# A change to a kernel

A Trainium2 kernel in raw Bass. Each change is traced through the code before it is run; then its result is given, and at the end why.

## The inputs

From the reference program:

~~~python
D_MODEL = 1024
BATCH = 1
SEQ = 1024
DEPTH = 1
HEAD_DIM = 64
N_SWA_HEADS = 8
N_SWA_KV = 2
WINDOW = 128
BLOCK = 128
N_DSA_HEADS = 4
N_IDX_HEADS = 4
IDX_DIM = 64
TOPK_MAX = 256
N_MEM_HEADS = 4
MEM_LEN = 256
N_BRANCH = 3
D_FF = 4 * D_MODEL
ROPE_THETA = 10000.0
EPS = 1e-6
SWA_WIDTH = N_SWA_HEADS * HEAD_DIM
SWA_KV_WIDTH = N_SWA_KV * HEAD_DIM
DSA_WIDTH = N_DSA_HEADS * HEAD_DIM
MEM_WIDTH = N_MEM_HEADS * HEAD_DIM
IN_SPLITS = (SWA_WIDTH, SWA_KV_WIDTH, SWA_KV_WIDTH,
             DSA_WIDTH, HEAD_DIM, HEAD_DIM,
             N_IDX_HEADS * IDX_DIM, IDX_DIM, N_IDX_HEADS,
             MEM_WIDTH, N_BRANCH * D_MODEL)
D_IN = sum(IN_SPLITS)
D_MIX = D_MODEL
D_MLSTM = D_MIX // 2
D_POOL = D_MIX - D_MLSTM
N_MLSTM_HEADS = 4
HEAD_DIM_2 = D_MLSTM // N_MLSTM_HEADS
POOL_WINDOWS = (2, 4, 8, 16)
N_POOL_GROUPS = len(POOL_WINDOWS)
POOL_GROUP_DIM = D_POOL // N_POOL_GROUPS
N_DIRS = 2
N_GATE_COLS = N_DIRS * 2 * N_MLSTM_HEADS
D_FF_2 = 4 * D_MODEL
CHUNK = 128
def setup_inputs(seed=0):
    out = dict(first_inputs(seed))
    for name, value in second_inputs(seed + 1).items():
        if name != "x":
            out[name + "_2"] = value
    return out
def setup_inputs(seed=0):
    import zlib
    import numpy as np
    out = dict(_drawn_inputs(seed))
    spreads = {}
    factors = {'g_mix': 5.251,
     'b_gate': 8.0,
     'sinks': 33.816,
     'g_mem': 8.0,
     'g_mlp': 2.777,
     'b_igate_2': 41.58,
     'g_head_2': 5.01}
    for name, (base, spread) in spreads.items():
        noise = np.random.default_rng([zlib.crc32(name.encode()), seed]).standard_normal(out[name].shape)
        drawn = base * np.exp(spread * noise) if base else spread * noise
        out[name] = __import__('jax').numpy.asarray(drawn.astype(out[name].dtype))
    for name, factor in factors.items():
        out[name] = (out[name] * factor).astype(out[name].dtype)
    return out
~~~

## The kernel

This version passes the check below. Parts that the changes do not touch are left out, as marked.

~~~python
import numpy as np
import concourse.bass as bass
from concourse import mybir
from collections import namedtuple
from contextlib import ExitStack
def build(nc, a, out):
    f32, f32r, i32 = mybir.dt.float32, mybir.dt.float32r, mybir.dt.int32
    ALU = mybir.AluOpType
    ACT = mybir.ActivationFunctionType
    AX = mybir.AxisListType
    ds = bass.ds
    P = 128
    S, D = 1024, 1024
    NT = S // P
    HALF = 512
# ... lines 16 to 39 left out
    with ctx:
        BASE = (nc.sbuf_base + 31) // 32 * 32
        def at(name, shape, dt, offset):
            return nc.alloc_sbuf_tensor_at(name, shape, dt, offset=BASE + offset)
        CH = 8 * 512 * 4
# ... lines 45 to 47 left out
        RAW0 = 4 * CH
# ... lines 49 to 65 left out
        ident = misc("ident", [P, P])
        cols = misc("cols", [P, P])
# ... lines 68 to 78 left out
        modc = misc("modc", [P, 48])
# ... lines 80 to 88 left out
        amod = misc("amod", [P, 16])
# ... lines 90 to 95 left out
        c_gmix, c_gmem, c_bgate, c_gmlp, c_gmix2, c_gffn2, c_ghead, c_pool, c_c = \
# ... lines 97 to 155 left out
        xn = at("xn", [P, NT, D], f32, s1)
# ... lines 157 to 161 left out
                  at(f"wq{p}_lo", [P, 4, P], f32r, 2 * CH + 4096 * (p - 1) + 2048)) for p in range(1, 8)}
        wt = [at(f"wsum{i}", [P, 4, P], f32, 2 * CH + 28672 + 2048 * i) for i in range(2)]
# ... lines 164 to 170 stand in the diff
        kept_b = [at("kept_b0", [P, 8, HALF], f32, s3), at("kept_b1", [P, 8, HALF], f32, 8192)]
        gained_sum = [at(f"gained_sum{j}", [P, HALF], f32, 40960 + 2048 * j) for j in range(4)]
        RING = (s3 + 16384, s1, s1 + 16384)
        ra_hi, ra_lo, rb_hi, rb_lo = [[at(f"ring_{n}{i}", [P, 2, HALF], f32r, o + 4096 * j) for i, o in enumerate(RING)]
                                      for j, n in enumerate(("a_hi", "a_lo", "b_hi", "b_lo"))]
        a_raw = [at(f"a_raw{i}", [P, 2, HALF], f32, o) for i, o in enumerate((0, 4096, RAW0, RAW0 + 4096))]
        b_raw = [at(f"b_raw{i}", [P, 2, HALF], f32, 24576 + 4096 * i) for i in range(4)]
# ... lines 178 to 209 left out
        yT = [act_pair("yT0", s2), act_pair("yT1", s3)]
        ybe = [at(f"yb_early_{n}", [P, 4, HALF], f32r, 8192 * i) for i, n in enumerate(("hi", "lo"))]
        bank = [ctx.enter_context(nc.psum_tensor(f"bank{i}", [P, 512], f32)) for i in range(8)]
        XB = bank[4:]
# ... lines 214 to 221 left out
        n_ss, n_v, n_sq, n_xn, n_tr, n_hi, n_lo = [sem("norm_" + n) for n in
# ... lines 223 to 270 left out
        w_s, wq_hi, wq_lo, made, c_add, c_rl, c_sq = [Late(s, 24) for s in (at_sc, at_s, at_mx, at_ex, at_pv, at_oh, at_ol)]
        sn = [Late(s, 24) for s in (at_p, at_tr, at_pt)]
        h_s, f_tr, h_f, h_hi, h_lo, ht_d, ht_p = [Late(s, 24) for s in (r_ab, r_q, r_tr, r_ev, is_sc, is_r, is_s)]
# ... lines 274 to 279 left out
        def wide(w, row, tiles=4):
# ... lines 281 to 303 left out
        C_V, C_G, C_O, C_U, C_K, C_QH, C_OUT2 = 15, 16, 17, 18, 19, 20, 21
        GV, GOO, GU, GQ, GO2 = 140, 152, 160, 176, 184
# ... lines 306 to 308 left out
        SEQ = [(1, 0)]
# ... lines 310 to 314 left out
        NP = len(SEQ)
        SPLIT = [v for v in SEQ if v[1] == 0] + [(p, u + 1) for p, u in SEQ if u + 1 < NU]
        WAT = {v: i + 1 for i, v in enumerate(SPLIT)}
# ... lines 318 to 373 left out
        def _(sp):
# ... lines 375 to 430 left out
            def local_gate(j):
                if j >= 4:
                    sp.wait_ge(l_part, j - 3)
                sp.dma_start(late[:, 2 + j % 4, :], gates_d[j * P:(j + 1) * P, HALF:S]).then_inc(lo_in[j % 4], 16)
# ... lines 435 to 468 left out
            def ff_loads(k, raw_after, x0, win, wout):
                units = win.rearrange("(k p) (u f) -> u p k f", p=P, f=256)
                rows = wout.rearrange("(v e g p) n -> v g p e n", e=2, g=2, p=P)
                def ada_load(q):
                    if q >= 2:
                        sp.wait_ge(ada_s, q - 1)
                    n, kk = q // 8, q % 8
                    sp.dma_start(adab[q % 2][:, :], a["w_ada_2"][0][kk * P:(kk + 1) * P, n * 512:(n + 1) * 512])\
                        .then_inc(ada_in[q % 2], 16)
                def unit(u):
                    sp.dma_start(ru[u % 2][:, :, :], units[u]).then_inc(u_in[u % 2].sem, 16)
                sp.wait_ge(w_lo, 8 * raw_after)
                unit(0)
# ... lines 482 to 491 stand in the diff
                    ada_load(1)
                for m, (p, u) in enumerate(SEQ):
# ... lines 494 to 498 left out
                    if p == 3 and u + 1 < NU:
                        hidden_out(k, u, False)
                        if u + 3 < NU:
                            sp.wait_ge(wq_lo.sem, wq_lo.base + NP * k + WAT[3, u + 1])
                            unit(u + 3)
                def a_load(s):
                    p, v = STEPS[s]
                    if s == 0:
                        sp.wait_ge(wq_lo.sem, wq_lo.base + NP * (k + 1))
# ... lines 508 to 513 left out
                def b_load(s):
# ... lines 515 to 517 left out
                    if s in (0, 4):
                        sp.wait_ge(made.sem, made.base + NP * k + AT[1 if s == 0 else 2, NU - 1])
                    if s == 8:
                        sp.wait_ge(c_add.sem, c_add.base + 48 * (k + 1))
                    if s in (10, 24):
                        sp.wait_ge(made.sem, made.base + NP * (k + 1))
# ... lines 524 to 530 left out
                for s in range(NS):
# ... lines 532 to 536 left out
                    if 3 <= s < 11:
                        if s == 3:
                            sp.wait_ge(made.sem, made.base + NP * (k + 1))
# ... lines 540 to 557 left out
            sp.wait_ge(n_xn, 26)
# ... lines 559 to 574 left out
            sp.wait_ge(group_done, GO2)
# ... lines 576 to 619 left out
        def _(pool):
            nc.gpsimd.memset(ident[:, :], 0.0).then_inc(ident_made, 1)
# ... lines 622 to 674 left out
            def split_lo(c, par):
                for p in range(8):
                    pool.wait_ge(w_hi, 8 * c + p + 1)
                    nc.gpsimd.tensor_tensor(W[par][1][:, p, :], raw[:, p % NRAW, :], W[par][0][:, p, :].bitcast(f32),
                                            ALU.subtract).then_inc(w_lo, 1)
# ... lines 680 to 695 left out
            def unit_sums(k, u, fourth=False):
# ... lines 697 to 699 left out
                if fourth:
                    pool.wait_ge(wq_lo.sem, wq_lo.base + NP * k + WAT[2, u])
                    nc.gpsimd.tensor_tensor(a12, a12, wt[1][:, :, :], ALU.subtract).then_inc(w_s.sem, 1)
                    return
                pool.wait_ge(u_in[u % 2].sem, u_in[u % 2].base + 16 * (8 * k + u // 2 + 1))
                if u:
                    pool.wait_ge(wq_lo.sem, wq_lo.base + NP * k + WAT[7, u - 1])
                nc.gpsimd.tensor_tensor(wt[0][:, :, :], a11, a21, ALU.subtract).then_inc(w_s.sem, 1)
# ... lines 708 to 710 left out
                nc.gpsimd.tensor_tensor(wt[1][:, :, :], a21, a11, ALU.subtract).then_inc(w_s.sem, 1)
                pool.wait_ge(w_s.sem, w_s.base + n + 3)
            def hidden_sums(k, u):
# ... lines 714 to 716 left out
                nc.gpsimd.tensor_tensor(x[:, T_S3, :], x[:, T_A11, :], x[:, T_A21, :], ALU.subtract).then_inc(h_s.sem, 1)
                nc.gpsimd.tensor_tensor(x[:, T_S1, :], x[:, T_A21, :], x[:, T_A22, :], ALU.add).then_inc(h_s.sem, 1)
                pool.wait_ge(h_s.sem, h_s.base + n + 2)
                nc.gpsimd.tensor_tensor(x[:, T_S2, :], x[:, T_S1, :], x[:, T_A11, :], ALU.subtract).then_inc(h_s.sem, 1)
                pool.wait_ge(h_s.sem, h_s.base + n + 3)
                nc.gpsimd.tensor_tensor(x[:, T_S4, :], x[:, T_A12, :], x[:, T_S2, :], ALU.subtract).then_inc(h_s.sem, 1)
            def ff_sums(k):
                pool.wait_ge(group_done, (GO2 if k else GO) + 8)
                unit_sums(k, 0)
                unit_sums(k, 0, True)
# ... lines 727 to 743 stand in the diff
                        hidden_sums(k, u - 1)
                    if u + 1 < NU:
# ... lines 746 to 749 left out
            def ff_b_sums(k):
                for p in (5, 6, 7, 4):
                    for v in range(8):
# ... lines 753 to 759 left out
                        nc.gpsimd.tensor_tensor(o, x, y, ALU.subtract).then_inc(b_s.sem, 1)
# ... lines 761 to 786 left out
            with nc.allow_non_contiguous_dma(reason="two rows of the modulation, from columns"):
                for k in (16, 40):
                    pool.dma_start(mod_d[k:k + 8, :].rearrange("k p -> p k"), modc[:, k:k + 8]).then_inc(mod_out, 16)
            for g in range(4):
                for h in range(2):
                    pool.wait_ge(p_lo, 2 * g + h + 1)
                    for d, o in ((yh_d, yb[g % 2][0]), (yl_d, yb[g % 2][1])):
                        pool.dma_start(d[g * P:(g + 1) * P, h * HALF:(h + 1) * HALF], o[:, :].bitcast(f32)).then_inc(p_out, 16)
            pool.wait_ge(group_done, GO2)
# ... lines 796 to 817 left out
            pool.wait_ge(made.sem, made.base + NP * 2)
# ... lines 819 to 822 left out
        def _(act):
            A_ = nc.scalar.activation
            def split_hi(c, par, used, pieces=range(8)):
                for p in pieces:
# ... lines 827 to 831 left out
                    A_(W[par][0][:, k, 0:n], raw[:, p % NRAW, 0:n], ACT.Copy).then_inc(w_hi, 1)
# ... lines 833 to 839 left out
            def norm_hi(n0, groups):
                for n, (dst, gain, w) in enumerate(groups):
                    act.wait_ge(n_tr, n0 + n + 1)
                    A_(dst, XB[(n0 + n) % 4][:, 0:w], ACT.Copy, scale=cols[:, gain:gain + 1]).then_inc(n_hi, 1)
# ... lines 844 to 854 left out
            for g in range(4):
                act.wait_ge(group_done, g + 1)
                A_(k_mT[:, g, :] if g < 2 else v_m[:, g - 2, :], bank[g % 4][:, 0:256], ACT.Copy).then_inc(group_free, 1)
            act.wait_ge(tab_r, 1)
            A_(sinT[:, :, 0:32], red[:, :, :], ACT.Sin).then_inc(tab_s, 1)
            A_(ang[:, :, :], red[:, :, :], ACT.Sin, scale=0.5).then_inc(tab_s, 1)
            def rope_evac(r, kind, t):
# ... lines 862 to 864 left out
                if kind == 0:
                    A_(q_sT[:, :, ts], x, ACT.Copy, scale=0.125).then_inc(r_ev, 1)
                elif kind == 1:
                    A_(k_sT[:, :, ts], x[:, 0:2, :], ACT.Copy)
                    A_(q_dT[:, :, ts], x[:, 2:4, :], ACT.Copy, scale=0.125).then_inc(r_ev, 1)
# ... lines 870 to 896 left out
            def att_oh(u):
# ... lines 898 to 900 left out
                A_(oh[u % 2][:, :], bank[2 + u % 2][:, 0:256], ACT.Copy).then_inc(at_oh, 1)
            def attend(u0, u1):
                for u in range(u0, u1 + 2):
# ... lines 904 to 909 left out
                    if u1 == NSWA and u % 4 == 1 and u > 1:
                        n = u // 4 - 1
                        act.wait_ge(qm_mm, n + 1)
                        A_(q_mT[:, 4 * (n // 2) + 2 * (n % 2):4 * (n // 2) + 2 * (n % 2) + 2, :],
                           XB[n % 2][:, :].rearrange("p (k q) -> p k q", q=256), ACT.Copy, scale=0.125).then_inc(qm_ev, 1)
# ... lines 915 to 926 left out
            A_(cact[:, :], cols[:, c_c:c_c + 8], ACT.Exp, scale=-1.0).then_inc(ada_e, 1)
# ... lines 928 to 968 left out
            def negated(b):
                act.wait_ge(sel_done, b - 1)
                n = (b + 1) * P
                A_(isc[b][:, 0:n], isc[b][:, 0:n], ACT.Copy, scale=-BIG).then_inc(sel_neg, 1)
            def dsa_exp(u):
# ... lines 974 to 976 left out
                A_(pd[u % 4][:, 0:n], pd[u % 4][:, 0:n], ACT.Exp, bias=nm[:, 0, c], accum_out=rs[:, 0, c]).then_inc(d_ex, 1)
            def dsa_pt(u):
                b, h = DSA[u]
                for j in range(b // 4 + 1):
# ... lines 981 to 985 left out
                    A_(ptd[i % 6][:, 0:m * P], bank[turn_bank(i)][:, 0:m * P], ACT.Copy).then_inc(d_pt, 1)
# ... lines 987 to 997 left out
            for v in range(18):
# ... lines 999 to 1010 left out
                if v >= 3 and v % 2 == 1:
# ... lines 1012 to 1015 left out
                    A_(oT[b // 4][0][:, 4:6, (b % 4) * P:(b % 4 + 1) * P],
                       bank[2][:, 0:256].rearrange("p (c q) -> p c q", q=P), ACT.Copy).then_inc(d_oh, 1)
            for n in range(16):
# ... lines 1019 to 1025 left out
                A_(mT[h][0][:, j, :], late[:, 2 * (j % 3), :] if h else stage[n % 2][:, 0, :], ACT.Copy).then_inc(st_hi, 1)
            split_hi(C_OUT + 1, 0, GO)
            def unit_hi(k, p, u):
# ... lines 1029 to 1032 left out
                if u:
                    act.wait_ge(made.sem, made.base + NP * k + AT[p, u - 1])
                A_(wq[p][0][:, :, :], unit_operand(p, u), ACT.Copy).then_inc(wq_hi.sem, 1)
# ... lines 1036 to 1043 left out
                A_(junk[:, :], xs[:, t, :], ACT.Square, accum_out=ss[:, t:t + 1]).then_inc(n_ss, 1)
            def roots(j, h):
                act.wait_ge(n_v, 3 + j)
# ... lines 1047 to 1078 stand in the diff
                        A_(hq[p][0][:, j, :], ft[i][:, j, :], ACT.Copy).then_inc(h_hi.sem, 1)
            def part_kept(k, u, i):
                p = (1, 6, 7)[i]
                act.wait_ge(made.sem, made.base + NP * k + AT[p, u])
                if u:
                    act.wait_ge(c_add.sem, c_add.base + 48 * k + 3 * u - (2, 0, 1)[i])
                elif i == 0:
                    act.wait_ge(xr_out.sem, xr_out.base + 128 * (k + 1))
                A_(snap_of(u, i), bank[u % 2][:, :], ACT.Copy).then_inc(sn[i].sem, 1)
            def squared(k, u, i):
                x = stage_of(u)[:, i, :]
                if i == T_A12:
                    act.wait_ge(made.sem, made.base + NP * k + AT[4, u])
# ... lines 1092 to 1141 left out
            def step_hi(k, s):
                p, v = STEPS[s]
                if s < 3:
                    act.wait_ge(made.sem, made.base + NP * k + AT[(6, 5, 7)[s], NU - 1])
# ... lines 1146 to 1148 left out
                A_(ra_hi[s % 3][:, :, :], a_raw[raw_slot(s)][:, :, :], ACT.Copy).then_inc(a_hi.sem, 1)
# ... lines 1150 to 1153 left out
                A_(rb_hi[s % 3][:, :, :], b_source(s), ACT.Copy).then_inc(b_hi.sem, 1)
# ... lines 1155 to 1157 left out
            def norm_mod_hi(n0, m0, a0, b0, tiles):
                for n in tiles:
# ... lines 1160 to 1168 left out
                    A_(h2[h][0][:, k, :], x, ACT.Copy).then_inc(n_hi, 1)
# ... lines 1170 to 1178 left out
            def value_out(t):
                g = V_AT[t]
                act.wait_ge(group_done, g + 1)
                A_(vx[:, t, :, 0:P], bank[g % 4][:, :].rearrange("p (h e) -> p h e", e=P), ACT.Copy).then_inc(group_free, 1)
            def gates_out(n):
                g = G_AT[n]
                act.wait_ge(group_done, g + 1)
                A_(grow[:, 256 * n:256 * n + 256], bank[g % 4][0:16, 0:256], ACT.Copy).then_inc(group_free, 1)
# ... lines 1187 to 1198 left out
            for n in range(8):
# ... lines 1200 to 1207 left out
                if n == 3:
# ... lines 1209 to 1211 left out
                    A_(rtmp0[:, :], rtmp0[:, :], ACT.Ln, bias=1.0).then_inc(l_l, 1)
# ... lines 1213 to 1219 left out
            for g in range(4):
                for h in range(2):
# ... lines 1222 to 1224 left out
                    A_(up[:, 8 + 512 * h:520 + 512 * h], bank[h][:, :], ACT.Copy).then_inc(group_free, 1)
# ... lines 1226 to 1233 left out
                for h in range(2):
                    act.wait_ge(group_done, GU + 4 * g + 2 + h + 1)
                    A_(khT[:, g, h * 512:(h + 1) * 512], bank[2 + h][:, :], ACT.Copy).then_inc(group_free, 1)
# ... lines 1237 to 1239 left out
                for h in range(2):
# ... lines 1241 to 1248 left out
                    A_(x, x, ACT.Copy, scale=cols[:, c_pool + g:c_pool + g + 1]).then_inc(p_hi, 1)
                    act.wait_ge(p_hi, 2 * n + 1)
                    A_(yb[g % 2][0][:, :], x, ACT.Copy).then_inc(p_hi, 1)
# ... lines 1252 to 1255 left out
            for c in range(8):
                act.wait_ge(k_tr, c + 1)
                A_(kn[c][:, :], XB[2 + c % 2][:, :], ACT.Copy).then_inc(k_n, 1)
# ... lines 1259 to 1299 left out
            for n in range(8):
                act.wait_ge(y_v2, n + 1)
                A_(yT[n // 4][0][:, n % 4, :], yv[:, n % 2, :], ACT.Copy).then_inc(y_hi, 1)
# ... lines 1303 to 1309 left out
            for t in range(4, 8):
                A_(xs[:, t, :], xs[:, t, :], ACT.Copy, scale=rst[:, 0, t:t + 1]).then_inc(n_mod, 1)
        @block.vector
        def _(dve):
# ... lines 1314 to 1319 left out
            def split_lo(c, par, pieces=range(8)):
                for p in pieces:
# ... lines 1322 to 1324 left out
                    tt(W[par][1][:, k, 0:n], raw[:, p % NRAW, 0:n], W[par][0][:, k, 0:n].bitcast(f32),
                       ALU.subtract).then_inc(w_lo, 1)
# ... lines 1327 to 1335 left out
            def norm_lo(n0, groups):
                for n, (hi, lo, gain, w) in enumerate(groups):
                    dve.wait_ge(n_hi, n0 + n + 1)
                    stt(lo, XB[(n0 + n) % 4][:, 0:w], cols[:, gain:gain + 1], hi.bitcast(f32), ALU.mult,
                        ALU.subtract).then_inc(n_lo, 1)
# ... lines 1341 to 1420 left out
            def att_lo(u):
                dve.wait_ge(at_oh, u + 1)
                tt(ol[u % 2][:, :], bank[2 + u % 2][:, 0:256], oh[u % 2][:, :].bitcast(f32), ALU.subtract).then_inc(at_ol, 1)
# ... lines 1424 to 1536 left out
            def select(b):
# ... lines 1538 to 1542 left out
                stt(s_, s_, t_, rel[:, 0:n], ALU.is_le, ALU.subtract).then_inc(sel_done, 1)
# ... lines 1544 to 1596 left out
            for v in range(19):
# ... lines 1598 to 1603 left out
                if v >= 4 and v % 2 == 0:
# ... lines 1605 to 1607 left out
                    tt(oT[b // 4][1][:, 4:6, q], bank[2][:, 0:256].rearrange("p (c q) -> p c q", q=P),
                       oT[b // 4][0][:, 4:6, q].bitcast(f32), ALU.subtract).then_inc(d_ol, 1)
            def merged_lo(n):
# ... lines 1611 to 1613 left out
                tt(mT[h][1][:, j, :], G, mT[h][0][:, j, :].bitcast(f32), ALU.subtract).then_inc(st_lo, 1)
# ... lines 1615 to 1653 left out
            def half_rows(h):
                for t in range(4 * h, 4 * h + 4):
                    tsc(xn[:, t, :], xs[:, t, :], rst[:, 0, t:t + 1], None, ALU.mult).then_inc(n_xn, 1)
            def unit_lo(k, p, u):
                dve.wait_ge(wq_hi.sem, wq_hi.base + NP * k + WAT[p, u])
                tt(wq[p][1][:, :, :], unit_operand(p, u), wq[p][0][:, :, :].bitcast(f32), ALU.subtract).then_inc(wq_lo.sem, 1)
            def first_unit_lo(k):
# ... lines 1661 to 1666 stand in the diff
                else:
                    first_unit_lo(0)
                for t in range(NT):
                    if c == 0 and t == 0:
                        dve.wait_ge(xs_in[0], 16 * 5)
# ... lines 1672 to 1677 stand in the diff
                    if c == 1:
                        dve.wait_ge(group_free, g + 1)
                        dve.sem_inc(x_add, 1)
# ... lines 1681 to 1686 stand in the diff
                x, q = stage_of(u)[:, i, :], 16 * k + u + 1
                p, b, j = {T_A11: (2, 2, 0), T_A22: (7, 3, 2), T_A21: (3, 3, 1)}[i]
                dve.wait_ge(made.sem, made.base + NP * k + AT[p, u])
# ... lines 1690 to 1695 left out
            def scale_columns(i, g, sc):
                x = amod[:, 8 * i:8 * i + 8]
                link(tsc(x, modc[:, sc:sc + 8], 1.0, None, ALU.add))
                link(tt(x, x, cols[:, g:g + 8], ALU.mult))
            def late_modulation(n):
# ... lines 1701 to 1703 left out
                for kk in range(8):
                    r = 8 * n + kk
                    x = late_w[LATE_BUF[r]][:, :]
                    dve.wait_ge(late_in[LATE_BUF[r]].sem, late_in[LATE_BUF[r]].base + 16 * LATE_NO[r])
                    if kk == 0:
                        l = tsc(o, x, cact[:, 0:1], None, ALU.mult)
                    else:
                        l = stt(o, x, cact[:, kk:kk + 1], o, ALU.mult, ALU.add)
                    l.then_inc(ada_s, 1)
                    dve.wait_ge(ada_s, r + 1)
            def late_columns(n):
                dve.wait_ge(ada_mm, max(n + 1, ADA_N + 3))
                tt(modc[:, 4 * n:4 * n + 4], XB[1][:, 4 * n:4 * n + 4], cols[:, c_ada + 4 * n:c_ada + 4 * n + 4], ALU.add)\
                    .then_inc(ada_ok, 1)
                dve.wait_ge(ada_ok, n - 5)
            def modulation(r):
                n, kk = r // 8, r % 8
                x = adab[r % 2][:, :]
                dve.wait_ge(ada_in[r % 2], 16 * (r // 2 + 1))
                if kk == 0:
# ... lines 1724 to 1726 left out
                else:
                    l = stt(adac[:, :], x, cact[:, kk:kk + 1], adac[:, :], ALU.mult, ALU.add)
# ... lines 1729 to 1761 stand in the diff
                else:
                    dve.wait_ge(st_done.sem, st_done.base + NS * k + 8 * o + 8)
# ... lines 1764 to 1780 left out
            def ff(k, beside):
# ... lines 1782 to 1797 left out
                if k == 0:
                    dve.wait_ge(ada_mm, ADA_N)
                    tt(modc[:, 0:28], bank[4][:, 0:28], cols[:, c_ada:c_ada + 28], ALU.add).then_inc(ada_ok, 1)
# ... lines 1801 to 1811 left out
            def step_lo(k, s):
# ... lines 1813 to 1817 left out
                tt(rb_lo[r][:, :, :], b_source(s), rb_hi[r][:, :, :].bitcast(f32), ALU.subtract).then_inc(b_lo.sem, 1)
            def norm_first_half(s):
# ... lines 1820 to 1826 left out
                for t in {52: (0, 1), 53: (2, 3)}.get(s, ()):
                    tsc(xq[:, t, :], xs[:, t, :], rst[:, 0, t:t + 1], None, ALU.mult).then_inc(n_xn, 1)
# ... lines 1829 to 1834 left out
            def gained(t, g0, gain):
                stt(xs[:, t, :], xs[:, t, :], rst[:, 0, t:t + 1], gain[:, :], ALU.mult, ALU.mult).then_inc(x_gain, 1)
                dve.wait_ge(x_gain, g0 + t + 1)
            def norm_mod_lo(n0, tiles):
                for n in tiles:
                    h, k = n // 8, n % 8
                    if n % 2 == 0:
                        x = XB[(n0 + n + 1) % 4][:, :]
                        dve.wait_ge(n_tr, n0 + n + 2)
                        tsc(x, x, amod[:, k + 1:k + 2], modc[:, k + 1:k + 2], ALU.mult, ALU.add).then_inc(n_mod2, 1)
# ... lines 1845 to 1912 left out
            tt(ec[:, 3, :, :], mp, cl, ALU.subtract).then_inc(l_ce, 1)
            for g in range(4):
# ... lines 1915 to 1936 left out
                for h in range(2):
                    m = 2 * g + h
                    dve.wait_ge(p_hi, 2 * m + 2)
                    tt(yb[g % 2][1][:, :], XB[m % 2][:, :], yb[g % 2][0][:, :].bitcast(f32), ALU.subtract).then_inc(p_lo, 1)
# ... lines 1941 to 2006 left out
            def y_value(n):
# ... lines 2008 to 2011 left out
                stt(yv[:, n % 2, :], XB[n % 4][:, :], cols[:, c_ghead + n % 4:c_ghead + n % 4 + 1], sg[:, n % 2, :],
                    ALU.mult, ALU.mult).then_inc(y_v2, 1)
            def y_low(n):
                dve.wait_ge(y_hi, n + 1)
                tt(yT[n // 4][1][:, n % 4, :], yv[:, n % 2, :], yT[n // 4][0][:, n % 4, :].bitcast(f32), ALU.subtract)\
# ... lines 2017 to 2026 left out
            for c in range(2):
                if c == 1:
# ... lines 2029 to 2034 stand in the diff
                    x, b = xs[:, t, 512 * c:512 * c + 512], bank[g % 4][:, :]
                    tt(b, b, rowv[:, 512 * c:512 * c + 512], ALU.mult).then_inc(gt_x, 1)
# ... lines 2037 to 2040 left out
                    if c == 0 and t < 4:
                        split_lo(C_OUT2 + 1, 0, (2 * t, 2 * t + 1))
# ... lines 2043 to 2048 stand in the diff
            evict(1, 6)
            half_rstd(9, 1)
# ... lines 2051 to 2055 left out
        def _(pe):
# ... lines 2057 to 2066 left out
            def group(g, b, width, pairs, rows=P, need=None):
                if not (isinstance(g, int) and g < 4):
                    pe.wait_ge(group_free, g - 3)
                product(bank[b][0:rows, 0:width], pairs, need).then_inc(group_done, 1)
# ... lines 2071 to 2086 left out
            nc.tensor.transpose(XB[0][:, P:P + NT], posf[:, :], ident[0:NT, 0:NT]).then_inc(cols_tr, 1)
# ... lines 2088 to 2267 left out
            def dsa_transposes(u):
                b, h = DSA[u]
                pe.wait_ge(d_p, u + 1)
                for j in range(b + 1):
# ... lines 2272 to 2274 left out
                    elif j % 4 == 0 and i >= 2:
                        pe.wait_ge(d_pt, i - (1 if i < RING3 + 2 else 2))
                    l = nc.tensor.transpose(bank[turn_bank(i)][:, (j % 4) * P:(j % 4 + 1) * P],
                                            pd[u % 4][:, j * P:(j + 1) * P], ident[:, :])
                    if j % 4 == 3 or j == b:
                        l.then_inc(d_tr, 1)
            def dsa_out(v):
# ... lines 2282 to 2285 left out
                for j in range(b + 1):
                    for e in range(2):
                        i = SLOT_OF[2 * v + e, j // 4]
# ... lines 2289 to 2294 stand in the diff
                      [((W[par][0][:, 2 * (k0 + k) + j // 4, cs], W[par][1][:, 2 * (k0 + k) + j // 4, cs]),
                        (oT[h][0][:, e0 + k, :], oT[h][1][:, e0 + k, :])) for k in range(ek)])
# ... lines 2297 to 2332 left out
            for c in range(2):
                par = (C_OUT + c) % 2
                chunk_ready(C_OUT + c)
                for t in range(NT):
# ... lines 2337 to 2342 stand in the diff
                           lambda n: (n_xn, 26) if n == 0 else None)
            def first_half_transposes(k0):
                transposes(24 + k0, [[xq[:, j, k * P:(k + 1) * P] for j in range(4)] for k in range(k0, k0 + 4)],
                           lambda n: (n_xn, 22) if n == 0 else None)
# ... lines 2347 to 2351 left out
            def late_modulation(n):
                pe.wait_ge(ada_s, 8 * n + 8)
                for e in range(4):
                    l = mm(XB[1][:, 4 * n + e:4 * n + e + 1], late_sum[(n - ADA_N) % 3][:, e * P:(e + 1) * P], one[:, :],
# ... lines 2356 to 2375 stand in the diff
                        pe.wait_ge(c_rl.sem, c_rl.base + 16 * k + u - 1)
                    elif p in (6, 7, 4):
                        pe.wait_ge(sn[{6: 0, 7: 1, 4: 2}[p]].sem, sn[{6: 0, 7: 1, 4: 2}[p]].base + 16 * k + u + 1)
                    elif p == 3:
                        pe.wait_ge(c_add.sem, c_add.base + 48 * k + 3 * u + 2)
                    elif p in (2, 5) and u:
                        pe.wait_ge(c_add.sem, c_add.base + 48 * k + 3 * u - (2 if p == 2 else 0))
                    o = bank[{2: 2, 5: 3, 3: 3}.get(p, u % 2)][:, :]
# ... lines 2384 to 2392 stand in the diff
                for s, (p, v) in enumerate(STEPS):
                    oi, r = s // 8, s % 3
# ... lines 2395 to 2399 left out
                    for e in range(2):
                        for j in range(4):
# ... lines 2402 to 2411 left out
                            o, js = sum_bank(p, j)[:, :], slice(j * P, (j + 1) * P)
# ... lines 2413 to 2421 left out
            def transposed(c, g0, behind=lambda n: None):
                par = c % 2
                for n in range(8):
                    f, h = n // 2, n % 2
                    group(g0 + n, n % 4, 512, [((W[par][0][:, k, f * P:(f + 1) * P], W[par][1][:, k, f * P:(f + 1) * P]),
                                                (h2[h][0][:, k, :], h2[h][1][:, k, :])) for k in range(8)], need=None if n else pieces_ready(c))
                    behind(n)
            def by_token(c, g0, width, act_, second_half=None):
                par = c % 2
                chunk_ready(c)
                for t in range(NT):
                    if t == 4 and second_half:
                        second_half()
                    group(g0 + t, t % 4, width, [(tok(act_, k, t), (W[par][0][:, k, 0:width], W[par][1][:, k, 0:width]))
                                                 for k in range(8)])
            def values(t):
                group(V_AT[t], V_AT[t] % 4, 512, [(tok(h2, k, t), (W[1][0][:, k, :], W[1][1][:, k, :])) for k in range(8)])
            def gates(n):
                q = slice((n % 2) * 256, (n % 2) * 256 + 256)
# ... lines 2441 to 2521 left out
            pe.wait_ge(group_free, GO2)
# ... lines 2523 to 2570 left out
            for t in range(4):
                q = slice(t * P, (t + 1) * P)
# ... lines 2573 to 2576 left out
            for n in range(8):
# ... lines 2578 to 2580 left out
                for j in range(4):
                    l = nc.tensor.transpose(XB[n % 4][:, j * P:(j + 1) * P], hsum[n // 4][:, j, (n % 4) * P:(n % 4 + 1) * P],
                                            ident[:, :])
                l.then_inc(y_tr, 1)
            pe.wait_ge(y_lo, 4)
            for t in range(4):
                half_product(t, [(tok(yT, k, t), (W2[0][:, k, :], W2[1][:, k, :])) for k in range(4)], False).then_inc(group_done, 1)
            pe.wait_ge(y_lo, 8)
            for t in range(4, 8):
                group(GO2 + t, t % 4, 512, [(tok(yT, k, t), (W2[0][:, k, :], W2[1][:, k, :])) for k in range(8)],
                      need=(lambda k: pe.wait_ge(yb_in[1], 32) if k == 4 else None) if t == 4 else None)
            pe.wait_ge(yb_in[0], 64)
            by_token(C_OUT2 + 1, GO2 + 8, 512, yT)
            ff(1, 26, GO2 + 16)
_INS = ["x", "mem", "positions", "g_mix", "w_in", "b_gate", "sinks", "g_mem", "w_mem_kv", "w_proj_swa",
        "w_proj_dsa", "w_proj_mem", "w_out", "g_mlp", "w_mlp_in", "w_mlp_out", "g_final", "c_2", "w_ada_2",
        "b_ada_2", "g_mix_2", "w_in_2", "b_igate_2", "b_fgate_2", "g_head_2", "w_pool_2", "pool_scale_2",
        "w_out_2", "g_ffn_2", "w_ff1_2", "w_ff2_2", "g_final_2"]
# ... lines 2599 to 2611 left out
~~~

## The check

Each version is built for the chip and then run in the instruction-level simulator with its race detector on. The run must end, and the outputs must be finite and agree with the reference within bounds. A version can fail by a data race, a semaphore race, a deadlock, NaN or inf, wrong values, a read of memory that it has not written, or a refusal by the build. The simulator fills memory that was never written with NaN and refuses most reads of bytes that still belong to an earlier tile.

## Change 1, to the kernel above

~~~diff
--- before.py
+++ after.py
@@ -164,7 +164,7 @@
         ru = [at("unit_raw0", [P, 8, 256], f32, RAW0), at("unit_raw1", [P, 8, 256], f32, 0)]
         hq = {p: (at(f"hq{p}_hi", [P, 4, HALF], f32r, o), at(f"hq{p}_lo", [P, 4, HALF], f32r, o + 8192))
               for p, o in ((1, s2), (2, s2 + 16384), (3, s3), (6, s3 + 16384), (5, s1), (7, s1 + 16384), (4, s0))}
-        ft = [at(f"hfull{i}", [P, 4, HALF], f32, 8192 * i) for i in range(4)]
+        ft = [at(f"hfull{i}", [P, 4, HALF], f32, 8192 * i if i else RAW0) for i in range(4)]
         stg = [at("hidden0", [P, 8, HALF], f32, 8192), at("hidden1", [P, 8, HALF], f32, s0 + 16384)]
         snap = [at(f"part{i}", [P, HALF], f32, 24576 + 2048 * i) for i in range(3)]
         chain_b = at("chain_b", [P, 16, HALF], f32, s2)
@@ -482,10 +482,10 @@
                 for t in range(NT):
                     sp.wait_ge(x_add, x0 + t + 1)
                     sp.dma_start(xr_d[k][:, t, :], xs[:, t, :]).then_inc(xr_out.sem, 16)
+                unit(1)
+                sp.wait_ge(wq_lo.sem, wq_lo.base + NP * k + WAT[3, 0])
                 sp.wait_ge(h_lo.sem, h_lo.base + 18 * k + 12)
                 sp.wait_ge(ht_p.sem, ht_p.base + 4 * k + 4)
-                unit(1)
-                sp.wait_ge(wq_lo.sem, wq_lo.base + NP * k + WAT[3, 0])
                 unit(2)
                 if k == 0:
                     ada_load(0)
@@ -727,17 +727,7 @@
                 if k:
                     pool.wait_ge(x_add, 24)
                     row(rowv, mod_row(5))
-                pool.wait_ge(h_f.sem, h_f.base + 16 * k + 16)
-                pool.wait_ge(ht_d.sem, ht_d.base + 4 * k + 2)
-                for r in range(2):
-                    j = slice(2 * r, 2 * r + 2)
-                    nc.gpsimd.tensor_tensor(ft[2][:, j, :], ft[3][:, j, :], ft[2][:, j, :], ALU.subtract).then_inc(ht_p.sem, 1)
-                pool.wait_ge(ht_d.sem, ht_d.base + 4 * k + 4)
-                pool.wait_ge(h_hi.sem, h_hi.base + 18 * k + 8)
-                pool.wait_ge(h_lo.sem, h_lo.base + 18 * k + 8)
-                for r in range(2):
-                    j = slice(2 * r, 2 * r + 2)
-                    nc.gpsimd.tensor_tensor(ft[1][:, j, :], ft[1][:, j, :], ft[0][:, j, :], ALU.subtract).then_inc(ht_p.sem, 1)
+                pool.wait_ge(h_lo.sem, h_lo.base + 18 * k + 16)
                 unit_sums(k, 1)
                 for u in range(NU):
                     if u:
@@ -1047,32 +1037,39 @@
                 A_(rst[:, 0, 4 * h:4 * h + 4], rst[:, 1, 4 * h:4 * h + 4], ACT.Sqrt).then_inc(n_sq, 1)
             def stats(j, h, junk, ready):
                 for t in range(4 * h, 4 * h + 4):
+                    if t == 7 and j in (1, 7):
+                        act.wait_ge(wq_lo.sem, wq_lo.base + NP * (j // 7) + WAT[3, 0])
+                        first_tokens(j // 7, range(4))
                     act.wait_ge(*ready(t))
                     row_sum(j, t, junk)
                 roots(j, h)
+            def full(k, n):
+                i, kk = n % 8, n % 4
+                act.wait_ge(f_tr.sem, f_tr.base + 16 * k + n + 1)
+                o, x = ft[2 * (n // 8) + i // 4][:, kk, :], XB[n % 4][:, :]
+                if k:
+                    l = A_(o, x, ACT.Identity, scale=amod[:, 8 + i:9 + i], bias=modc[:, 24 + i:25 + i])
+                else:
+                    l = A_(o, x, ACT.Copy, scale=cols[:, c_gmlp + i:c_gmlp + i + 1])
+                l.then_inc(h_f.sem, 1)
+            def first_tokens(k, tiles):
+                for n in tiles:
+                    full(k, n)
+                    act.wait_ge(h_f.sem, h_f.base + 12 * k + n + 1)
+                    A_(hq[1 + n // 4][0][:, n % 4, :], ft[n // 4][:, n % 4, :], ACT.Copy).then_inc(h_hi.sem, 1)
             def ff_setup(k):
-                def full(n):
-                    i, kk = n % 8, n % 4
-                    act.wait_ge(f_tr.sem, f_tr.base + 16 * k + n + 1)
-                    o, x = ft[2 * (n // 8) + i // 4][:, kk, :], XB[n % 4][:, :]
-                    if k:
-                        l = A_(o, x, ACT.Identity, scale=amod[:, 8 + i:9 + i], bias=modc[:, 24 + i:25 + i])
-                    else:
-                        l = A_(o, x, ACT.Copy, scale=cols[:, c_gmlp + i:c_gmlp + i + 1])
-                    l.then_inc(h_f.sem, 1)
-                for n in range(8):
-                    full(n)
-                    act.wait_ge(h_f.sem, h_f.base + 16 * k + n + 1)
-                    A_(hq[1 + n // 4][0][:, n % 4, :], ft[n // 4][:, n % 4, :], ACT.Copy).then_inc(h_hi.sem, 1)
-                for n in range(8, 16):
-                    full(n)
+                first_tokens(k, range(4, 8))
+                for n in range(8, 16, 2):
+                    full(k, n)
                 part_kept(k, 0, 0)
                 for p, i in ((5, 0), (6, 0), (7, 2), (4, 1), (3, 3)):
                     for r in range(2):
                         if p in (5, 6):
-                            act.wait_ge(ht_d.sem, ht_d.base + 4 * k + 2 * (p - 5) + r + 1)
+                            act.wait_ge(ht_d.sem, ht_d.base + 8 * k + 4 + 2 * (p - 5) + r + 1)
                         elif p != 3:
                             act.wait_ge(ht_p.sem, ht_p.base + 4 * k + (0 if p == 7 else 2) + r + 1)
+                        else:
+                            act.wait_ge(ht_d.sem, ht_d.base + 8 * k + 4)
                         if p == 4 and r == 0:
                             act.wait_ge(xr_out.sem, xr_out.base + 128 * (k + 1))
                         j = slice(2 * r, 2 * r + 2)
@@ -1661,6 +1658,13 @@
                 for p, u in SEQ:
                     if u == 0:
                         unit_lo(k, p, 0)
+            def hidden_lo(k, p, i, n, j, w):
+                dve.wait_ge(h_hi.sem, h_hi.base + 18 * k + n + 1)
+                tt(hq[p][1][:, j:j + w, :], ft[i][:, j:j + w, :], hq[p][0][:, j:j + w, :].bitcast(f32), ALU.subtract)\
+                    .then_inc(h_lo.sem, 1)
+            def first_tokens_lo(k, tiles):
+                for n in tiles:
+                    hidden_lo(k, 1 + n // 4, n // 4, n, n % 4, 1)
             for c in range(2):
                 if c == 0:
                     split_lo(C_OUT + 1, 0)
@@ -1672,6 +1676,8 @@
                     elif c == 0 and t == 5:
                         dve.wait_ge(xs_in[1], 16 * 3)
                     g = GO + 8 * c + t
+                    if c == 1 and t == 7:
+                        first_tokens_lo(0, range(3))
                     dve.wait_ge(group_done, g + 1)
                     x = xs[:, t, 512 * c:512 * c + 512]
                     tt(x, x, bank[g % 4][:, :], ALU.add).then_inc(group_free, 1)
@@ -1681,6 +1687,7 @@
                         if t == 5:
                             half_rstd(0, 0)
                             half_rows(0)
+            first_tokens_lo(0, range(3, 4))
             half_rstd(1, 1)
             half_rows(1)
             def hidden_added(k, u, i):
@@ -1729,33 +1736,43 @@
                 l.then_inc(ada_s, 1)
                 dve.wait_ge(ada_s, r + 1)
             def ff_setup(k):
-                def low(p, i, n, j, w):
-                    dve.wait_ge(h_hi.sem, h_hi.base + 18 * k + n + 1)
-                    tt(hq[p][1][:, j:j + w, :], ft[i][:, j:j + w, :], hq[p][0][:, j:j + w, :].bitcast(f32), ALU.subtract)\
-                        .then_inc(h_lo.sem, 1)
-                for n in range(8):
-                    low(1 + n // 4, n // 4, n, n % 4, 1)
+                def difference(o, x, y, done):
+                    for r in range(2):
+                        j = slice(2 * r, 2 * r + 2)
+                        tt(ft[o][:, j, :], ft[x][:, j, :], ft[y][:, j, :], ALU.subtract).then_inc(done.sem, 1)
+                def low(p, i, n):
+                    for r in range(2):
+                        hidden_lo(k, p, i, n + r, 2 * r, 2)
+                first_tokens_lo(k, range(4, 8))
+                for n in range(9, 16, 2):
+                    i, kk = n % 8, n % 4
+                    dve.wait_ge(f_tr.sem, f_tr.base + 16 * k + n + 1)
+                    o, x = ft[2 + i // 4][:, kk, :], XB[n % 4][:, :]
+                    if k:
+                        l = tsc(o, x, amod[:, 8 + i:9 + i], modc[:, 24 + i:25 + i], ALU.mult, ALU.add)
+                    else:
+                        l = tsc(o, x, cols[:, c_gmlp + i:c_gmlp + i + 1], None, ALU.mult)
+                    l.then_inc(ht_d.sem, 1)
                 dve.wait_ge(h_lo.sem, h_lo.base + 18 * k + 8)
-                dve.wait_ge(h_f.sem, h_f.base + 16 * k + 12)
-                for r in range(2):
-                    j = slice(2 * r, 2 * r + 2)
-                    tt(ft[0][:, j, :], ft[2][:, j, :], ft[0][:, j, :], ALU.subtract).then_inc(ht_d.sem, 1)
-                dve.wait_ge(ht_d.sem, ht_d.base + 4 * k + 2)
-                for r in range(2):
-                    low(5, 0, 8 + r, 2 * r, 2)
-                dve.wait_ge(h_f.sem, h_f.base + 16 * k + 16)
+                dve.wait_ge(h_f.sem, h_f.base + 12 * k + 10)
+                dve.wait_ge(ht_d.sem, ht_d.base + 8 * k + 4)
+                difference(0, 2, 0, ht_d)
+                dve.wait_ge(ht_d.sem, ht_d.base + 8 * k + 6)
+                low(5, 0, 8)
+                dve.wait_ge(h_f.sem, h_f.base + 12 * k + 12)
                 dve.wait_ge(h_lo.sem, h_lo.base + 18 * k + 10)
-                for r in range(2):
-                    j = slice(2 * r, 2 * r + 2)
-                    tt(ft[0][:, j, :], ft[3][:, j, :], ft[0][:, j, :], ALU.subtract).then_inc(ht_d.sem, 1)
-                dve.wait_ge(ht_d.sem, ht_d.base + 4 * k + 4)
-                for r in range(2):
-                    low(6, 0, 10 + r, 2 * r, 2)
+                difference(0, 3, 0, ht_d)
+                dve.wait_ge(ht_d.sem, ht_d.base + 8 * k + 8)
+                low(6, 0, 10)
+                difference(2, 3, 2, ht_p)
                 dve.wait_ge(xr_out.sem, xr_out.base + 128 * (k + 1))
                 hidden_added(k, 0, T_A11)
-                for n, (p, i) in enumerate(((7, 2), (4, 1), (3, 3))):
-                    for r in range(2):
-                        low(p, i, 12 + 2 * n + r, 2 * r, 2)
+                dve.wait_ge(ht_p.sem, ht_p.base + 4 * k + 2)
+                low(7, 2, 12)
+                difference(1, 1, 0, ht_p)
+                dve.wait_ge(ht_p.sem, ht_p.base + 4 * k + 4)
+                low(4, 1, 14)
+                low(3, 3, 16)
             def sum_ready(k, o, j):
                 if j < 3:
                     dve.wait_ge(bk_done.sem, bk_done.base + 21 * k + 3 * o + j + 1)
@@ -2029,6 +2046,8 @@
                     first_unit_lo(1)
                 for t in range(NT):
                     g = GO2 + 8 * c + t
+                    if c == 1 and t == 7:
+                        first_tokens_lo(1, range(3))
                     dve.wait_ge(group_done, g + 1)
                     if c == 0 and t % 4 == 0:
                         dve.wait_ge(x2_in[t // 4], 16)
@@ -2043,6 +2062,7 @@
                     if c == 1 and t == 5:
                         half_rstd(6, 0)
                         half_rows(0)
+            first_tokens_lo(1, range(3, 4))
             half_rstd(7, 1)
             half_rows(1)
             ff(1, last_first_half)
@@ -2289,6 +2309,17 @@
                         l = mm(bank[2][64 * e:64 * e + 64, p * P:(p + 1) * P], v_d[:, j, :],
                                ptd[i % 6][:, (j % 4) * P:(j % 4 + 1) * P], start=(j == 0), stop=(j == b))
                 l.then_inc(d_pv, 1)
+            def hidden_transpose(k, x0, n):
+                if n % 8 == 0:
+                    pe.wait_ge(n_xn, x0 + n // 2 + 4)
+                if n in (13, 15):
+                    pe.wait_ge(ht_d.sem, ht_d.base + 8 * k + (n - 11) // 2)
+                elif n >= 4:
+                    pe.wait_ge(h_f.sem, h_f.base + 12 * k + (n - 3 if n < 12 else n // 2 + 3))
+                for j in range(4):
+                    l = nc.tensor.transpose(XB[n % 4][:, j * P:(j + 1) * P],
+                                            xn[:, n // 8 * 4 + j, (n % 8) * P:(n % 8 + 1) * P], ident[:, :])
+                l.then_inc(f_tr.sem, 1)
             def projected(g, h, j, par, k0, e0, ek):
                 cs = slice((j % 4) * P, (j % 4 + 1) * P)
                 group(g, 4 + g % 4, 512,
@@ -2337,6 +2368,9 @@
                     if c == 0 and t % 4 == 0:
                         pe.wait_ge(st_lo, 8 * (t // 4 + 1))
                     g = GO + 8 * c + t
+                    if c == 1 and t == 7:
+                        for n in range(4):
+                            hidden_transpose(0, 10, n)
                     group(g, g % 4, 512, [(tok(mT, k, t), (W[par][0][:, k, :], W[par][1][:, k, :])) for k in range(8)])
             def second_half_transposes(k0):
                 transposes(32 + k0, [[xn[:, 4 + j, k * P:(k + 1) * P] for j in range(4)] for k in range(k0, k0 + 4)],
@@ -2356,20 +2390,14 @@
                            start=True, stop=True)
                 l.then_inc(ada_mm, 1)
             def ff(k, x0, g1):
-                for n in range(16):
-                    if n % 8 == 0:
-                        pe.wait_ge(n_xn, x0 + n // 2 + 4)
-                    if n >= 4:
-                        pe.wait_ge(h_f.sem, h_f.base + 16 * k + n - 3)
-                    for j in range(4):
-                        l = nc.tensor.transpose(XB[n % 4][:, j * P:(j + 1) * P],
-                                                xn[:, n // 8 * 4 + j, (n % 8) * P:(n % 8 + 1) * P], ident[:, :])
-                    l.then_inc(f_tr.sem, 1)
+                for n in range(4, 8):
+                    hidden_transpose(k, x0, n)
                 pe.wait_ge(group_free, g1)
-                if k == 0:
-                    pe.wait_ge(h_f.sem, h_f.base + 16)
                 for m, (p, u) in enumerate(SEQ):
-                    if u == 0:
+                    if u == 0 and p == 2:
+                        for n in range(8, 12):
+                            hidden_transpose(k, x0, n)
+                    if u == 0 and p > 2:
                         pe.wait_ge(h_lo.sem, h_lo.base + 18 * k + H_READY[p])
                     pe.wait_ge(wq_lo.sem, wq_lo.base + NP * k + WAT[p, u])
                     if p == 1 and u >= 2:
@@ -2384,9 +2412,13 @@
                     fresh = p in (1, 2, 5)
                     (lh, ll), (rh, rl) = wq[p], hq[p]
                     for q in range(4):
+                        if u == 0 and p <= 2:
+                            pe.wait_ge(h_lo.sem, h_lo.base + 18 * k + 4 * p - 3 + q)
                         mm(o, lh[:, q, :], rh[:, q, :], start=(fresh and q == 0), stop=False, skip_group_check=True)
                         mm(o, lh[:, q, :], rl[:, q, :], start=False, stop=False, skip_group_check=True)
                         l = mm(o, ll[:, q, :], rh[:, q, :], start=False, stop=(q == 3), skip_group_check=True)
+                        if u == 0 and p == 2:
+                            hidden_transpose(k, x0, 12 + q)
                     l.then_inc(made.sem, 1)
                     if k == 0 and m in ADA_MM:
                         modulation(ADA_MM[m])
~~~

### Trace

1. Hunks in order.
 - `ft[0]` moves from offset 0 to RAW0 (8 KiB, 4 slots of 2 KiB).
 - sp: `unit(1)` (into `ru[1]` at offset 0, 32 KiB wide by 8*256*4 = 8192 B) moves before the waits; `unit(2)` (into `ru[0]` at RAW0) now waits on WAT[3,0], h_lo 12, ht_p 4.
 - pool: the two differences `ft[2]`, `ft[1]` are removed, with six waits; a wait for h_lo 16 replaces them before `unit_sums(k, 1)`.
 - act: `stats` runs `first_tokens` at t == 7 for j in (1, 7); `full` takes even n only from 8; bases of h_f change from 16k to 12k; ht_d bases from 4k to 8k.
 - dve: `hidden_lo`, `first_tokens_lo`, odd `full`, all differences.
 - pe: `hidden_transpose`, the first four in the last projection group, 8..11 before p == 2, 12..15 inside p == 2's loop.

2. Sizes. `ru[1]` is [P, 8, 256] f32 = 8192 B at offset 0, exactly the old `ft[0]`. `ft[0]` now overlays `ru[0]` at RAW0, also 8192 B. So unit 0's raw data must be consumed before `full(k, 0)` writes `ft[0]`. Readers of `ru[0]` for u=0 are `unit_operand` in unit_hi/unit_lo and the pool's sums. Act waits for `wq_lo.base + NP * (j // 7) + WAT[3, 0]` before `first_tokens`. SPLIT begins with all (p, 0) in SEQ order; if (3,0) is the last of the seven, this covers all unit 0 splits on DVE. The old sp line waited for WAT[3,0] before `unit(2)`, which overwrites `ru[0]`; that wait served the same purpose, so (3,0) is the last reader. Pool sums are read by the splits of their products, so they precede wq_lo. Closed by that wait.

3. Does `wq_lo` WAT[3,0] get reached before act blocks? DVE runs `first_unit_lo(0)` in the c loop before `for t in range(NT)`; it needs wq_hi from act `unit_hi`, issued earlier than stats (the act lines between are left out). For k=1, `first_unit_lo(1)` sits in the c == 1 branch before t. Pool `unit_sums(k,0)` waits group_done GO+8, i.e. the end of c=0. `unit_sums(k,0,True)` waits WAT[2,0]. All come before c=1, t=7 on DVE. No cycle is visible.

4. Act stall at t == 7: stats(1, 1) handles rows 4..7; `first_tokens` before row 7. It needs f_tr 1..4. PE issues transposes 0..3 just before group c=1, t=7, with `n_xn` x0+4 = 14 (n=0). n_xn 14 needs DVE `half_rows(0)`, made at c=1, t=5 after `half_rstd(0,0)`, which needs act roots(0-ish, h=0) from stats of rows 0..3. Rows 0..3 need additions c=1 t≤3. PE has issued group c=1 t=6 before, and DVE is at t=5/6. PE blocks on n_xn until DVE completes t=5 and half_rows; DVE t=5 waits group_done GO+14, already issued by PE. Good.
 XB banks 4..7: groups use bank[g % 4], 0..3. Earlier users of XB[0..3] at this moment: `projected` uses banks 4 + g%4, evicted before mT; for k=1, y transposes XB[n%4] consumed by y_value before yT, before the products. And for k=0, ADA modulation writes bank[4][:, 0:28]: when? In ff, `if k == 0 and m in ADA_MM: modulation(...)`, after the transposes.

5. That deserves tracing: bank[4] is XB[0]. Before the change all 16 transposes ended before m = 0 and the removed line `if k == 0: pe.wait_ge(h_f.sem, h_f.base + 16)` made XB[0] free before the modulation columns. Now transposes 8 and 12 into XB[0] occur at p == 2. SEQ begins `[(1, 0)]`; lines 310–314 are left out. If p=2 follows soon and ADA_MM's first m is later than p=2's, transposes come first; then a modulation matmul onto bank[4] would need transpose 12's read (act `full(0, 12)`) done. Is there an order? n=12 is read by act, h_f. Products p > 2 wait `h_lo >= H_READY[p]`; p=5 is H_READY 10, which follows DVE `dve.wait_ge(h_f.sem, 12k+10)`. The h_f count: n=0..7 give 8, n=8 → 9, 10 → 10, 12 → 11, 14 → 12. So p=5 covers h_f 10 (n=8, 10); `ht_d` 4 covers odd. p=6 (H_READY 12) covers h_f 12. So n=12's read is covered by product 6 at the latest. Modulation's ada_s wait also requires DVE `modulation(r)`, r = 8n+7, whose place on DVE is in `ff`, after `ff_setup(k)` seemingly, since `def ff(k, beside)` has lines left out. ada_load(0) on sp is issued after `unit(2)` in `if k == 0:`, which waits ht_p 4; ht_p 4 on DVE follows h_f 12. So the first ada_in increment comes only after h_f 12 and ada_s after that. PE `modulation` presumably waits ada_s (as `late_modulation` does, `pe.wait_ge(ada_s, 8 * n + 8)`). XB[0] is thus free by then, if ADA_MM calls wait; its body is left out.

6. Transposes' WAR in XB. n=4..7: h_f ≥ 12k + n−3, so n=4 needs 1 (full 0). n=8: 8−3 = 5 (full 4). n=11: 8 (full 7). n=12: 12//2+3 = 9 (full 8). n=14: 10 (full 10). n=13: ht_d ≥ 8k+1 (n=9). n=15: 8k+2 (n=11). All correct. For k=1 the first four have no h_f wait: XB of the y path; y_lo waits order them, as products read yT whose `y_v2` read XB, and chunks c=0, c=1 follow. Late users: `XB[1][:, 4n..]` late modulation; `late_columns` waits read; the call site is left out.

7. PE interleaving of transposes within an open accumulation group. At p=2, o = bank[2]; transposes go to banks 4..7. An fp32 transpose is a write with start flags in its own bank; bank 2's bits are untouched. Fine. p=2's loop: each `q` then `hidden_transpose(12+q)`; `l` is the matmul still, since the function has its own local `l`. `l.then_inc(made)` good.

8. Deadlock at p=2: matmul q waits h_lo 4*2−3+q = 5+q; p=1: 1+q. h_lo 8 comes from `first_tokens_lo(4..8)`, needing h_hi, needing f_tr 5..8, issued at ff start. Transpose 8 needs h_f 5, 11 needs 8: act first_tokens(4..8). No dependency on later PE. Transpose 8 also waits n_xn x0 + 8 = 18 for k=0: half_rows(1). DVE order: after t=7 `first_tokens_lo(3..4)`, half_rstd(1,1), half_rows(1), then ff → ff_setup. half_rstd needs act's roots after row 7. Row 7's ready is x_add, from DVE c=1 t=7. DVE `first_tokens_lo(0, range(3))` comes before adding t=7: needs h_hi 1..3, from act at t == 7 before row 7's wait; act before that needs rows 4..6, added. No cycle. `first_tokens` on act issues 0..3 all before row 7, needing f_tr 4, all transposes 0..3 before PE group t=7: no h_f needed. Good. Group t=7 waits group_free g−3, DVE t=3. Good.

9. p=1 product, m=0: previously PE waited `group_free, g1` and h_f 16 at k=0. g1 still stands. p=1 with u=0 writes bank[0], in group use; g1 covers. p=2's bank 2 too.
 hq[1] is at s2, hq[2] s2+16384. `first_tokens` now writes hq[1]_hi [4,512] at s2 while PE runs the last projection groups t=7 at c=1, which read mT and W. What lies at s2? yT[0] = act_pair("yT0", s2), and `yT[1]` at s3. For k=1: by_token(C_OUT2+1, GO2+8, 512, yT), group t = 7 with tok(yT, k, 7). yT[0] covers either the first 4 chunks of 8 (n//4, n%4: y index n = 0..7, yT[n//4][0][:, n%4]). The y values n//4 split... `pe.wait_ge(y_lo, 4)` then half_product for k in range(4) over t in 0..3, then y_lo 8 for t 4..7. So yT[0] is token half 0 (with k in 0..3; k 4..7 from `ybe`/yb pieces). Therefore tok(yT, k, 7) reads yT[1] at s3, and t=0..3 read yT[0] at s2.

10. Then hq[1] write at s2 during group t=7 needs t ≤ 3's reads done: act's chain f_tr follows on PE after groups 4..6; PE matmuls complete in order, so transposes complete after. Rows' additions also cover t≤6. So yT[0] is dead. For k=0, mT[h] analogously by `mT[h][0]`, h half; `merged_lo` indexes h, j. mT's address is left out, but if halves lie at s2 and s3, the same reading holds.

11. Next: by_token for k=1 is the generic `by_token`; the diff has no insertion of transposes 0..3 there for k=1. The k=0 loop gains `for n in range(4): hidden_transpose(0, 10, n)`. `ff(k, x0, g1)` now issues only n 4..7. `by_token(c, g0, width, act_, second_half=None)` calls `second_half` at t == 4 only, and the final call is `by_token(C_OUT2 + 1, GO2 + 8, 512, yT)` then `ff(1, 26, GO2 + 16)`, unchanged. Could left-out lines give it? The printed body of by_token is complete: t == 4 hook and group. Lines 2523–2570 come before the y transposes. So who issues transposes 0..3 at k=1?

12. Trace k=1: act stats(7, 1) at t == 7 calls first_tokens(1, range(4)); `full(1, 0)` waits f_tr.base + 16 + 1. f_tr holds 16 after k=0. PE reaches ff(1): the first is hidden_transpose(1, 26, 4), n=4: waits h_f ≥ base + 12 + 1. h_f at k=0's end is 12; the 13th comes from full(1, 0). Act waits f_tr 17, which only transpose 4's increment gives. Even earlier, DVE at c=1, t=7 waits in `first_tokens_lo(1, range(3))` for h_hi 18+1, from act. PE waits h_f 13. All three wait for ever.

13. Could the printed text hide it? The after side's PE hunk at `@@ -2337` covers only `hidden_transpose(0, 10, n)`, and by_token and the tail of the PE block are printed whole from `pe.wait_ge(y_lo, 4)` to `ff(1, 26, GO2 + 16)`. Is `half_product` or `need` a place? Need at t == 4 of c=0 waits yb_in only. half_product is left out, but it serves c=0 t<4, before xn of k=1 exists: n_xn 30 comes from half_rows(0) at c == 1, t == 5, and `hidden_transpose` did not exist before the diff, so no unchanged line could call it. That closes the question: nothing issues f_tr 17 apart from ff.

14. The remaining check: counts for h_lo 18 per k: 8 + 2·5 = 18, matching. ht_p 4 per k, ht_d 8 per k: 4 + 4. Consistent. Pool's h_lo 16 before `unit_sums(k,1)`, which reads `ru[1]` at offset 0, loaded early by sp after xr_out loads; no ft there now.

15. Forecast: the counts and buffers of the first pass hold, but the second feed-forward lacks its first four transposes, and PE, act and DVE stand on f_tr, h_f and h_hi in a cycle on every schedule. The run is expected to hang after the first pass.

Verdict before the run: it deadlocks (chance of passing: 4 in 100).

### Result

The version deadlocked.

~~~text
DeadlockException: Deadlock detected!
simulate(): machine quiescent with 50 timeline(s) still parked — deadlock:
  core 0 I-12479: parked on SemWait { wait: SyncWait { sync_type: semaphore, id: 132, ant_name: Some("rope_ev"), wait_mode: sem_ge_imm, wait_value: Some(43), wait_reg: None }, receive_overhead_ns: 7 }
  core 0 I-1647: parked on SemWait { wait: SyncWait { sync_type: semaphore, id: 254, ant_name: Some("x_add"), wait_mode: sem_ge_imm, wait_value: Some(24), wait_reg: None }, receive_overhead_ns: 0 }
  core 0 I-22959: parked on SemWait { wait: SyncWait { sync_type: semaphore, id: 131, ant_name: Some("rope_tr"), wait_mode: sem_ge_imm, wait_value: Some(37), wait_reg: None }, receive_overhead_ns: 29 }
[cut]
~~~

## Trying a fix

Step 12 found this. In the message, cut after three waits, `rope_tr` 37 is `h_f` at 24 + 12 + 1, `rope_ev` 43 is `h_hi` at 24 + 18 + 1, and `x_add` 24 is Pool's wait behind them. The second pass needs transposes 0 to 3 before its last group.

~~~diff
--- before.py
+++ after.py
@@ -2459,5 +2459,5 @@
                                                 (h2[h][0][:, k, :], h2[h][1][:, k, :])) for k in range(8)], need=None if n else pieces_ready(c))
                     behind(n)
-            def by_token(c, g0, width, act_, second_half=None):
+            def by_token(c, g0, width, act_, second_half=None, before_last=None):
                 par = c % 2
                 chunk_ready(c)
@@ -2465,4 +2465,6 @@
                     if t == 4 and second_half:
                         second_half()
+                    if t == 7 and before_last:
+                        before_last()
                     group(g0 + t, t % 4, width, [(tok(act_, k, t), (W[par][0][:, k, 0:width], W[par][1][:, k, 0:width]))
                                                  for k in range(8)])
@@ -2623,5 +2625,6 @@
                       need=(lambda k: pe.wait_ge(yb_in[1], 32) if k == 4 else None) if t == 4 else None)
             pe.wait_ge(yb_in[0], 64)
-            by_token(C_OUT2 + 1, GO2 + 8, 512, yT)
+            by_token(C_OUT2 + 1, GO2 + 8, 512, yT,
+                     before_last=lambda: [hidden_transpose(1, 26, n) for n in range(4)])
             ff(1, 26, GO2 + 16)
 _INS = ["x", "mem", "positions", "g_mix", "w_in", "b_gate", "sinks", "g_mem", "w_mem_kv", "w_proj_swa",
~~~

Transposes 0 to 3 wait for `n_xn` 30, which `half_rows(0)` gives after group t = 5, already issued. They raise `f_tr` to 16 + 4, so `first_tokens(1, range(4))` runs and frees `h_hi` and `h_f`. The y path has finished with XB by `y_lo` 8. The risk is a second fault in the second pass: the early writes at s2 and RAW0, or the left-out junk operand of `stats`, may meet a live buffer. A pass is more likely. Chance of passing: 82 in 100.

The patched version passed the check.

The run confirms that the patch cures the fault; it was not run on a chip. The three hunks form one hook, and none was tested alone. It gives up no overlap the change set out to make. The cause's "`x_add` 24 is Pool's wait" is too sure: the message names no engine, and SP's `sp.wait_ge(x_add, x0 + t + 1)`, whose `x0` is not printed, can also wait for 24. The cause's "needs transposes 0 to 3 before its last group" is too strict: issued behind that group and ahead of transpose 4, they would break the cycle too (not run).

## Why change 1 failed

The deciding rule is in the code: a wait cannot end when its only increment is on a queue that is itself held, through other waits, by that wait. Before the change `ff` issued all sixteen transposes in its own loop, `for n in range(16):`, so each pass had its own whatever its caller did. A chip running these waits would hang too (not run).

The trace in hindsight. The trace's forecast was right, and steps 11 to 13 decided it. The patched version supplies just the transposes that step 11 found missing.

Step 1 is false in "with six waits": the removed Pool block holds five (`h_f`, `ht_d` twice, `h_hi`, `h_lo`). Its "32 KiB wide" is false too: `ru[1]` takes 8*256*4 = 8192 B, which is 8 KiB, as step 2 says. Step 11's "now issues only n 4..7" is false: at p == 2 `ff` also issues 8 to 15. Step 14's "after xr_out loads" is false: those DMAs store `xs` into `xr_d`.

Steps 2, 3, 5, 6, 9 and 10 lean on left-out lines: the order in `SEQ`, `H_READY`, the body of `modulation`, the address of `mT`. The patched version keeps that arrangement, so the check found no fault there.

To carry over. When a producer's first trips are hoisted out of a shared per-pass function, check that every pass still issues them, because the consumers in each pass wait for those trips.
